# Backbone of gated FFN, S5 and LRU blocks with modulated layer norms

A Trainium2 kernel in Tile, and a series of changes to it. Each change is traced through the code, then its result is given.

`backbone` keeps the residual `r` in SBUF as eight blocks of 128 channels by 384 columns and runs `ffn`, `s5`, `ffn`, `ffn`, `lru` and `ffn` over it. The projection weights arrive by DMA in `raw` tiles, are split into `hi` and `lo` parts, and are multiplied on the TensorEngine with split activations such as `hh` and `hl` into PSUM banks. `Norm.pre` starts the next block's products early; `stats` and `spread` then give `rs` and `ms`, and `rest` normalizes `r`, writes `hh` and `hl`, and scales `r` with `lag` and `lab` for the residual. In `lru`, `gates`, `decay`, `root` and `scan` build the recurrence per block of 128 channels, and `gelu` supplies the gate in `gt`. Tile adds the semaphores and assigns the slots, while `tc.manual_schedule` fixes the order of the TensorEngine throughout and of VectorE and ScalarE in `lru`.

## The inputs

The reference program's inputs, by name, type and shape:

~~~text
x_prompt: float32 [1, 128, 1024]
x_sample: float32 [1, 256, 1024]
c: float32 [1, 1024]
state_s5: float32 [1, 1, 2, 2, 64, 64]
state_lru: float32 [1, 1, 2, 1024]
c_ctx: float32 [1024]
ada_w: float32 [2, 1024, 9216]
ada_b: float32 [2, 9216]
ln_g: float32 [2, 3, 1024]
ln_b: float32 [2, 3, 1024]
ffn_w_up: float32 [2, 2, 1024, 5632]
ffn_w_down: float32 [2, 2, 2816, 1024]
s5_w_in: float32 [1, 1024, 1024]
s5_a_re: float32 [1, 2, 64, 64]
s5_a_im: float32 [1, 2, 64, 64]
s5_log_dt: float32 [1, 2, 64]
s5_b_re: float32 [1, 64, 64, 16]
s5_b_im: float32 [1, 64, 64, 16]
s5_c_re: float32 [1, 64, 16, 64]
s5_c_im: float32 [1, 64, 16, 64]
s5_d: float32 [1, 1024]
s5_w_glu: float32 [1, 1024, 2048]
lru_w_in: float32 [1, 1024, 2048]
lru_conv_w: float32 [1, 4, 1024]
lru_conv_b: float32 [1, 1024]
lru_w_a: float32 [1, 2, 16, 64, 64]
lru_b_a: float32 [1, 2, 1024]
lru_w_x: float32 [1, 2, 16, 64, 64]
lru_b_x: float32 [1, 2, 1024]
lru_lambda: float32 [1, 2, 1024]
lru_w_out: float32 [1, 1024, 1024]
~~~

## The kernel

This version passes the check below. Parts that the changes do not touch are left out, as marked.

~~~python
from contextlib import ExitStack
import numpy as np
import concourse.bass as bass
from concourse import mybir
F32 = mybir.dt.float32
F32R = mybir.dt.float32r
I32 = mybir.dt.int32
ET = mybir.EngineType
AF = mybir.ActivationFunctionType
OP = mybir.AluOpType
PSUM = bass.MemoryType.PSUM
DRAM = bass.MemoryType.DRAM
D = 1024
NP, NS = 128, 256
N = NP + NS
KT = 8
FT = 22
ALPHA = 4.0 ** 0.25
EPS = 1e-5
Q = 8
NC_ = 49
ADA_BUFS = 3
ADA_VEC = [(0, 2, 2)] + [(1, s, kind) for s in range(3) for kind in range(3)]
NX = N + 4
CP = 64
LAG = 22
OSV = 1, 1, 1, 1, 0, 0, 0, 0
PRO = 3
AHEAD = 7
SK = 0
ADAS = 4, 2
STG = 5
COLS = ((0, NP, 0), (NP, N, 1))
def vw(t, off, dims, p0=0, np_=None):
    ps, n = t.ap[0]
    n = n if np_ is None else np_
    return bass.AP(t.tensor, t.offset + p0 * ps + off, [[ps, n]] + [list(d) for d in dims])
def backbone(ctx, tc, a, o):
    nc = tc.nc
    V, S, G, PE = nc.vector, nc.scalar, nc.gpsimd, nc.tensor
    def pool(name, bufs=1, **k):
        return ctx.enter_context(tc.tile_pool(name=name, bufs=bufs, **k))
    def phase(st, name, side="left"):
        return st.enter_context(tc.tile_pool(name=name, bufs=1, side=side, reuse_waits="tile"))
    const = pool("const")
    rawp = pool("raw", 7)
    hip = pool("hi", 5)
    lop = pool("lo", 5)
# ... lines 49 to 56 left out
    def psum():
        return mmp.tile([128, 512], F32, name="mm", tag="mm")
    def psaux():
        return aux.tile([128, 512], F32, name="aux", tag="aux")
    def wtile():
        return scr.tile([128, N], F32, name="w", tag="w", bufs=4)
    cond = const.tile([128, KT, 38], F32, name="cond")
    G.memset(cond, 0.0)
    cs = sml.tile([128, KT, 2], F32, name="cs", tag="gs")
    nc.sync.dma_start(cs, a["cond"])
    mod = {}
    for l in range(2):
        for s in range(3):
            mod[l, s] = const.tile([128, 3, KT, 2], F32, name=f"mod{l}{s}")
# ... lines 71 to 89 left out
    vec = [None] * 4
    def ada_room(pool, bufs):
        assert not any(x[2] for x in ada_loaded)
        ada_extra[:] = pool, bufs, 0
    def ada_load(cap=99, q=nc.gpsimd):
        while ada_todo and len(ada_loaded) < min(cap, ADA_BUFS + ada_extra[1]):
            extra = ada_extra[2] < ada_extra[1]
            pool = ada_extra[0] if extra else adp
            w = pool.tile([128, 4, 256], F32, name="adaw", tag="adaw", bufs=ada_extra[1] if extra else ADA_BUFS)
            ada_extra[2] += extra
            c = ada_todo.pop(0)
            l, s, group, j, kh = c
            kind, tp = group[j]
            q.dma_start(w, a["ada_w"][l, s, kind * 4 + tp, kh])
            ada_loaded.append((c, w, extra))
    def ada_fill(n=1, load=True, bank=psaux, flush=True):
        for _ in range(n):
            if not ada_loaded:
                return
            (l, s, group, j, kh), w, extra = ada_loaded.pop(0)
            ada_extra[2] -= extra
            if kh == 0:
                if flush:
                    ada_flush(bank)
                ada_acc[0] = bank()
            acc = ada_acc[0]
            for q in range(4):
                PE.matmul(acc[32 * q:32 * q + 32, :256], cond[:, kh * 4 + q, 6 - 2 * j:38 - 2 * j], w[:, q, :],
                          start=kh == 0, stop=kh == 1, tile_position=(0, 32 * q))
            if load:
                ada_load()
            if kh == 1:
                if j == 0:
                    ada_acc[1] = evp.tile([128, 256], F32, name="adae", tag="adae")
                    S.activation(ada_acc[1], acc[:, :256], AF.Copy)
                else:
                    V.tensor_tensor(ada_acc[1], ada_acc[1], acc[:, :256], op=OP.add)
                if j == len(group) - 1:
                    ada_pend.append((l, s, group, ada_acc[1]))
    def vec_pool():
        st = ExitStack()
        vec[3] = vp = phase(st, "vec")
        vec[:2] = vp.tile([128, 2, D], F32, name="cb"), adp.tile([128, 512], mybir.dt.bfloat16, name="dump", tag="adaw", bufs=ADA_BUFS)
        nc.sync.dma_start(vec[0], bass.AP(a["condr"].tensor, 0, [[0, 128], [1, 2 * D]]))
        S.activation(vec[0], vec[0], AF.Silu)
        return st
    def ada_vec():
# ... lines 137 to 141 left out
        if t == 0:
            vec[2] = vec[3].tile([128, KT, 2, 2], F32, name="part", tag="part")
# ... lines 144 to 149 left out
        if t == KT - 1:
# ... lines 151 to 153 left out
            ada_done.update((l, s, kind, tp) for tp in range(4))
    def ada_flush(bank=psaux):
        while ada_pend:
            l, s, group, ev = ada_pend.pop(0)
# ... lines 158 to 165 left out
            ada_done.update((l, s, *x) for x in group)
    def ada_need(l, s, kinds=(0, 1, 2), tps=range(4), flush=True):
        while True:
            need = [x for x in ((l, s, k, t) for k in kinds for t in tps) if x not in ada_done]
            if not need or not flush and ada_pend:
                return
            if need[0][:3] in ADA_VEC:
                ada_vec()
            elif any((l, s, *x) in need for p in ada_pend for x in p[2] if p[:2] == (l, s)) or not ada_loaded:
                ada_flush()
            else:
                ada_fill(load=ada_extra[0] is None)
                if ada_extra[0] is not None:
                    ada_load(len(ada_loaded) + len(ada_todo) - 48, q=nc.sync)
    def load_const(name):
        t = const.tile(list(a[name].shape), F32, name="c_" + name)
# ... lines 182 to 190 left out
    r = act.tile([128, KT, N], F32, name="r")
    def load_x(*ks):
        for k in ks:
            nc.sync.dma_start(r[:, k, :], a["x"][k])
    load_x(0, 1)
    zero = const.tile([1, 32], F32R, name="zero")
    G.memset(zero.bitcast(F32), 0.0)
    omean = const.tile([128, 1], F32, name="omean")
    G.memset(omean, 1.0 / D)
    hh = act.tile([128, KT, 392], F32R, name="hh")
    hl = act.tile([128, KT, 392], F32R, name="hl")
    lag = const.tile([128, 6, KT], F32, name="lag")
    lab = const.tile([128, 6, KT], F32, name="lab")
    def fetched(src, n):
        raw = rawp.tile([128, 1024], F32, name="raw", tag="raw")
        nc.sync.dma_start(raw[:, :n], src)
        return raw
    def split_raw(raw, n, E=S):
        hi = hip.tile([128, 1024], F32R, name="hi", tag="hi")
        lo = lop.tile([128, 1024], F32R, name="lo", tag="lo")
        if E is S:
            S.activation(hi[:, :n], raw[:, :n], AF.Copy)
        else:
            E.tensor_copy(hi[:, :n], raw[:, :n])
        V.tensor_tensor(lo[:, :n], raw[:, :n], hi[:, :n], op=OP.subtract)
        return hi, lo
    def stream(src, n):
        return split_raw(fetched(src, n), n)
    def mm3(ps, w, c, xh, xl, start, stop):
# ... lines 220 to 222 left out
        PE.matmul(ps, lo[:, c:c + 128], xh, start=False, stop=stop)
    def load_pairs(srcs):
        return [[stream(src[:, kh * 1024:kh * 1024 + 1024], 1024) for src in srcs] for kh in range(2)]
    def pairs(w, n, xh, xl, at={}):
        ps = [(psum(), psum()) for _ in w[0]]
        for k in range(KT):
            if k in at:
                at[k]()
            for i, t in enumerate(w[k // 4]):
                if (k, i) in at:
                    at[k, i]()
                for ag in range(2):
                    mm3(ps[i][ag][:, :n], t, k % 4 * 256 + ag * 128, xh[:, k, :n], xl[:, k, :n], k == 0, k == KT - 1)
        return ps
    def load_singles(srcs):
        return [stream(src, 1024) for src in srcs]
    def singles(w, n, xh, xl, at={}):
        ps = [psum() for _ in w]
        for k in range(KT):
            if k in at:
                at[k]()
            for i, t in enumerate(w):
                mm3(ps[i][:, :n], t, k * 128, xh[:, k, :n], xl[:, k, :n], k == 0, k == KT - 1)
        return ps
    def params(i, t0=0, t1=KT, out=None):
        m = mod[divmod(i, 3)]
        if out is None:
            out = (sml.tile([128, KT, 2], F32, name="gs", tag="gs"), sml.tile([128, KT, 2], F32, name="bs", tag="bs"))
# ... lines 251 to 263 left out
    def modulate(k, gs, bs):
        h = wtile()
        for c0, c1, g in COLS:
            S.activation(h[:, c0:c1], r[:, k, c0:c1], AF.Identity, bias=bs[:, k, g:g + 1], scale=gs[:, k, g:g + 1])
        split_act(h, k, N)
    class Norm:
        def __init__(self, i):
            self.i = i
            self.sums = (scr.tile([128, N], F32, name="sum1", tag="sum1", bufs=1),
                         scr.tile([128, N], F32, name="sum2", tag="sum2", bufs=1))
            self.last = []
            self.st = ExitStack()
            if i < 5:
# ... lines 277 to 279 left out
                self.ph = pp.tile([128, KT, NX], F32R, name="ph")
                self.pl = pp.tile([128, KT, NX], F32R, name="pl")
# ... lines 282 to 285 left out
        def add(self, m):
# ... lines 287 to 290 left out
            else:
                sq = wtile()
                S.activation(sq, r[:, m, :], AF.Square)
                if self.i == 5 and m == KT - 1:
                    self.last = [(r[:, m, :], sq)]
                    return
                V.tensor_tensor(s1, s1, r[:, m, :], op=OP.add)
                V.tensor_tensor(s2, s2, sq, op=OP.add)
            if self.i < 5:
                w = wtile()
                for c0, c1, g in COLS:
                    S.activation(w[:, c0:c1], r[:, m, c0:c1], AF.Copy, scale=self.gs[:, m, g:g + 1])
                S.activation(self.ph[:, m, :N], w, AF.Copy)
                V.tensor_tensor(self.pl[:, m, :N], w, self.ph[:, m, :N], op=OP.subtract)
        def pre(self, load, group, srcs, n, then, early):
            srcs = [srcs[j:j + n] for j in range(0, len(srcs), n)]
            w, ps = [load(srcs[0])], []
            for j in range(len(srcs)):
                if j + 1 < len(srcs):
                    w.append(load(srcs[j + 1]))
                ps = ps + group(w[j], NX, self.ph, self.pl, {0: {4: self.stats}, 1: {4: self.spread}}.get(j, {}))
            nxt = load(then)
            early(ps)
            self.rest()
            return ps, nxt
        def stats(self):
            st = psaux()
            terms = [self.sums, *self.last]
            PE.matmul(st[:, 0:6], vw(zero, 0, [[0, 128]]), zero[:, 0:6], start=True, stop=False)
            for e, t in enumerate(terms):
                for j in range(2):
                    for c in range(3):
                        PE.matmul(st[:, j * 3 + c:j * 3 + c + 1], t[j][:, 128 * c:128 * c + 128], omean,
                                  start=False, stop=e == len(terms) - 1 and (j, c) == (1, 2))
            t = lambda n, w=3: sml.tile([128, w], F32, name=n, tag=n)
            mv, t3, nv, yn = t("mv", 6), t("t3"), t("nv"), t("yn", 6)
            y3, nm = yn[:, 0:3], yn[:, 3:6]
            E = V if self.i == 5 else G
            S.activation(mv, st[:, 0:6], AF.Copy)
            E.tensor_tensor(t3, mv[:, 0:3], mv[:, 0:3], op=OP.mult)
            E.tensor_tensor(t3, mv[:, 3:6], t3, op=OP.subtract)
            E.tensor_scalar(t3, t3, 0.0, EPS, op0=OP.max, op1=OP.add)
            E.tensor_scalar(nv, t3, -0.5, None, op0=OP.mult)
            E.tensor_scalar(y3.bitcast(I32), t3.bitcast(I32), -0.5, float(0x5F3759DF), op0=OP.mult, op1=OP.add)
            for _ in range(3):
                E.tensor_tensor(t3, y3, y3, op=OP.mult)
                E.tensor_tensor(t3, t3, nv, op=OP.mult)
                if E is V:
                    V.scalar_tensor_tensor(y3, t3, 1.5, y3, op0=OP.add, op1=OP.mult)
                    continue
                E.tensor_scalar(t3, t3, 1.5, None, op0=OP.add)
                E.tensor_tensor(y3, t3, y3, op=OP.mult)
            E.tensor_scalar(nm, mv[:, 0:3], -1.0, None, op0=OP.mult)
            E.tensor_tensor(nm, nm, y3, op=OP.mult)
            hi, lo = (sml.tile([128, 6], F32R, name=n, tag=n) for n in ("sthi", "stlo"))
            E.tensor_copy(hi, yn)
            E.tensor_tensor(lo, yn, hi, op=OP.subtract)
            self.stat = hi, lo
        def spread(self):
            self.rs = scr.tile([128, N], F32, name="rs", tag="rs", bufs=1)
            self.ms = scr.tile([128, N], F32, name="ms", tag="ms", bufs=1)
            for j, dst in enumerate((self.rs, self.ms)):
                ps = psaux()
                for c in range(3):
                    for e, v in enumerate(self.stat):
                        PE.matmul(ps[:, c * 128:c * 128 + 128], vw(v, 3 * j + c, [[0, 128]]), identr,
                                  start=e == 0, stop=e == 1)
                S.activation(dst, ps[:, :N], AF.Copy)
        def rest(self):
            i = self.i
            for k in range(KT):
                V.tensor_tensor(r[:, k, :], r[:, k, :], self.rs, op=OP.mult)
                V.tensor_tensor(r[:, k, :], r[:, k, :], self.ms, op=OP.add)
                modulate(k, self.gs, self.bs)
                G.tensor_scalar(r[:, k, :], r[:, k, :], lag[:, i, k:k + 1], lab[:, i, k:k + 1],
                                op0=OP.mult, op1=OP.add)
        def final(self):
            i = self.i
            on = {k: G if k in (2, 5) else V for k in range(KT)}
            scale = lambda k: on[k].tensor_tensor(r[:, k, :], r[:, k, :], self.rs, op=OP.mult)
            with tc.manual_schedule(engines={ET.DVE, ET.Activation, ET.Pool}):
                scale(0)
                scale(2)
                scale(1)
                for k in (0, 1, 3, 2, 4, 6, 5, 7):
                    if k > 2:
                        scale(k)
                    on[k].tensor_tensor(r[:, k, :], r[:, k, :], self.ms, op=OP.add)
                    S.activation(r[:, k, :], r[:, k, :], AF.Identity, bias=ln_b[:, i, k:k + 1],
                                 scale=ln_g[:, i, k:k + 1])
                    nc.sync.dma_start(o["y"][k], r[:, k, :])
        def apply(self, ps):
            gw = sml.tile([128, 4], F32, name="gw", tag="gw", bufs=4)
            V.tensor_copy(gw, ps[:, N:NX])
            t = wtile()
            V.tensor_tensor(t, ps[:, :N], self.rs, op=OP.mult)
            for c0, c1, g in COLS:
                V.scalar_tensor_tensor(t[:, c0:c1], self.ms[:, c0:c1], gw[:, g:g + 1], t[:, c0:c1],
                                       op0=OP.mult, op1=OP.add)
            return t, (gw[:, 2:3], gw[:, 3:4])
        def close(self):
            self.st.close()
    def ffn(i, splits, prev, side, before_last=None, first=None):
# ... lines 394 to 396 left out
        gate = sml.tile([128, KT, 2], F32, name="gate", tag="gate")
        nf0 = sum(splits[:1])
        zs = []
        def finish(z):
            zh = zp.tile([128, N], F32R, name="zh", tag="zh", bufs=max(splits))
            zl = zp.tile([128, N], F32R, name="zl", tag="zl", bufs=max(splits))
# ... lines 403 to 405 left out
        def evac(pa, pg):
            sl = scr.tile([128, N], F32, name="sl", tag="sl")
            z = wtile()
            S.activation(sl, pg[:, :N], AF.Silu)
            V.tensor_tensor(z, sl, pa[:, :N], op=OP.mult)
            finish(z)
        def evac_pre(pa, pg):
            sl = scr.tile([128, N], F32, name="sl", tag="sl")
            tg, bg = prev.apply(pg)
            ta, ba = prev.apply(pa)
            for c0, c1, g in COLS:
                S.activation(sl[:, c0:c1], tg[:, c0:c1], AF.Silu, bias=bg[g])
            for c0, c1, g in COLS:
                V.scalar_tensor_tensor(ta[:, c0:c1], ta[:, c0:c1], ba[g], sl[:, c0:c1], op0=OP.add, op1=OP.mult)
            finish(ta)
        with ExitStack() as st:
            f0 = 0
            up = lambda f: a["up"][l, s, f]
            for si, nf in enumerate(splits):
                zs.clear()
                f = f0
                if si == 0:
                    if prev is None:
                        f = 3
                        pss = first(lambda kh: [stream(up(j)[:, kh * 1024:kh * 1024 + 1024], 1024) for j in range(f)])
                        zp = phase(st, f"z{i}")
                        for ps in pss:
                            evac(*ps)
                    else:
                        zp = phase(st, f"z{i}")
                        f = 3
                        pss, w = prev.pre(load_pairs, pairs, [up(j) for j in range(f)], 1, [up(f)],
                                          lambda pss: evac_pre(*pss[0]))
                        for ps in pss[1:]:
                            evac_pre(*ps)
                        prev.close()
                        evac(*pairs(w, N, hh, hl)[0])
                        f += 1
                while f < f0 + nf:
                    w = load_pairs([up(f)])
                    if not ada_loaded:
                        ada_load(q=nc.sync)
                    evac(*pairs(w, N, hh, hl, {k: side for k in (0, 2, 4, 6)[:SK if i and f + 1 == f0 + nf else 4]})[0])
                    f += 1
                if si == 0:
                    ada_need(l, s3)
                    G.tensor_scalar(gate, mod[l, s3][:, 2], 0.5, None, op0=OP.mult)
                if si == last:
                    if before_last is not None:
                        before_last()
                    norm = Norm(i)
                for m in range(KT):
                    ps = psum()
                    ws = [stream(a["down"][l, s, m, :, (f0 + k0) * 128:(f0 + min(k0 + 8, nf)) * 128],
                                 (min(k0 + 8, nf) - k0) * 128) for k0 in range(0, nf, 8)]
                    for k in range(nf):
# ... lines 462 to 471 left out
    etd = dram.tile([16, 128, 1024], F32, name="etd")
    gd = dram.tile([16, 128, 1024], F32, name="gd")
    kd = dram.tile([2048, 240], F32, name="kd")
    td = dram.tile([128, 64, 128], F32, name="td")
    ud = dram.tile([KT, Q, 16, 8, NC_], F32, name="ud")
    yd = dram.tile([KT, Q, 16, 8, NC_], F32, name="yd")
    a8 = const.tile([128, 2, 2, 64], F32, name="a8")
    PI2 = (1.5703125, 4.837512969970703125e-4, 7.54978995489188e-8)
    MAGIC = 12582912.0
# ... lines 481 to 497 left out
    def s5_tables(gp_):
        par = gp_.tile([128, 192], F32, name="s5par")
        nc.sync.dma_start(par, a["s5a"])
        dsk = gp_.tile([128, 16], F32, name="s5dsk")
        nc.sync.dma_start(dsk, a["s5d"])
        mask = gp_.tile([128, 16], F32, name="s5mask")
        nc.sync.dma_start(mask, a["s5mask"])
        are, aim, ldt = par[:, 0:64], par[:, 64:128], par[:, 128:192]
        dt, mag, ang, kq, rr, z, sn, cs, t0, t1 = [gp_.tile([128, 64], F32, name=f"s5t{j}") for j in range(10)]
# ... lines 507 to 544 left out
        pw = gp_.tile([128, 2, 9, 64], F32, name="s5pw", tag="gch", bufs=2)
# ... lines 546 to 550 left out
        tp = gp_.tile([128, 2, 640], F32, name="s5tp")
        tq = gp_.tile([128, 640], F32, name="s5tq")
# ... lines 553 to 560 left out
        for h in (1, 2, 4):
            P = lambda ri, e: vw(pw, ri * 576 + e * 64, [[64, h], [1, 64]])
            B = lambda ri: vw(pw, ri * 576 + h * 64, [[0, h], [1, 64]])
# ... lines 564 to 582 left out
        pe = gp_.tile([128, 2, 8, 64], F32, name="s5pe")
        pg = gp_.tile([128, 2, 10, 64], F32, name="s5pg")
# ... lines 585 to 592 left out
        def build_e(ch):
            g0 = ch * 4
            bc = gp_.tile([128, 4, 64], F32, name="s5bc", tag="bc", bufs=2)
            nc.sync.dma_start(bc, a["s5bc"][ch])
            ncr = gp_.tile([128, 64], F32, name="s5ncr", tag="ncr")
            V.tensor_scalar(ncr, bc[:, 2, :], -1.0, None, op0=OP.mult)
            bb = gp_.tile([128, 2, 80], F32, name="s5bb", tag="bb", bufs=2)
# ... lines 600 to 604 left out
            E = gp_.tile([128, 4, 2, 128], F32, name="s5E", tag="ech")
# ... lines 606 to 610 left out
        def build_g(ch, bc, ncr):
            g0 = ch * 4
            Gt = gp_.tile([128, 4, 2, 160], F32, name="s5G", tag="gch", bufs=2)
# ... lines 614 to 626 left out
        def store_e(ch, E):
            eo = gp_.tile([128, 1024], F32, name="s5eo", tag="eo")
# ... lines 629 to 635 left out
        def taps(ch, bb, Gt):
            kx = (psum(), psum())
            for ri in range(2):
                for d in range(2):
                    for q in range(4):
                        PE.matmul(kx[d][32 * q:32 * q + 32, 0:128], bb[64 * d:64 * d + 64, ri, q * 16:q * 16 + 32],
                                  Gt[64 * d:64 * d + 64, q, ri, 32 * d:32 * d + 128],
                                  start=ri == 0, stop=ri == 1, tile_position=(64 * d, 32 * q))
            ks = gp_.tile([128, 240], F32, name="s5ks", tag="ks")
            S.activation(ks[:, 0:128], kx[1][:, 0:128], AF.Copy)
            S.activation(ks[:, 128:240], kx[0][:, 16:128], AF.Copy)
            V.tensor_tensor(ks[:, 112:128], ks[:, 112:128], kx[0][:, 0:16], op=OP.add)
            V.scalar_tensor_tensor(ks[:, 112:128], mask, dsk[:, ch:ch + 1], ks[:, 112:128], op0=OP.mult, op1=OP.add)
            nc.gpsimd.dma_start(kd[ch * 128:ch * 128 + 128], ks)
# ... lines 650 to 667 left out
    gen = [None]
    def beside(slots, n, soon=0, nvec=0):
        c = [0, 0]
        n += nvec
        def side():
            c[0] += 1
            if gen[0] is None and c[0] > slots:
                return
            if c[1] < n and (c[0] * n >= (c[1] + 1) * slots or c[1] < soon and c[0] % 2 == 0):
                c[1] += 1
                (ada_vec if c[1] <= nvec else ada_fill)()
            elif gen[0] is not None:
                with tc.high_priority(offset=-120):
                    next(gen[0], None)
        return side
    est = ExitStack()
    early = []
    def s5(i, prev):
        l, s3 = divmod(i, 3)
        with ExitStack() as st:
            sa = phase(st, "s5a")
            Ut = sa.tile([128, 64 * NC_ + 16], F32, name="s5U")
            G.memset(Ut[:, 64 * NC_:], 0.0)
            U = Ut[:, :64 * NC_].rearrange("p (g c) -> p g c", c=NC_)
            ucols = lambda g, w=CP: Ut[:, g * NC_:g * NC_ + w]
            def stage():
                return sa.tile([128, Q, NC_], F32, name="s5stg", tag="stg", bufs=STG)
            by_channel = lambda d, m: d[m].rearrange("t j g c -> (j g) t c")
            by_place = lambda d, m: d[m].rearrange("t j g c -> (t j) (g c)")
            sin = lambda m: a["s5in"][m // 2, :, (m % 2) * 1024:(m % 2) * 1024 + 1024]
            def proj(ms, ps, pre):
                for m, p in zip(ms, ps):
                    stg = stage()
                    G.memset(stg[:, :, 16:17], 0.0)
                    if pre:
                        t, b = prev.apply(p)
                    else:
                        t, b = p, (0.0, None)
                    inp = t[:, 0:128].rearrange("p (c t) -> p t c", t=Q)
                    ins = t[:, 128:384].rearrange("p (c t) -> p t c", t=Q)
                    V.tensor_scalar(stg[:, :, 0:16], inp, b[0], None, op0=OP.add)
                    if pre:
                        S.activation(stg[:, :, 17:49], ins, AF.Identity, bias=b[1])
                    else:
                        S.activation(stg[:, :, 17:49], ins, AF.Copy)
                    nc.scalar.dma_start(by_channel(ud, m), stg)
            def place(ms):
                for m in ms:
                    nc.gpsimd.dma_start(U[:, m * 8:m * 8 + 8, :].rearrange("p g c -> p (g c)"), by_place(ud, m))
            ps, nxt = prev.pre(load_singles, singles, [sin(j) for j in range(6)], 2, [sin(6), sin(7)],
                               lambda ps: proj(range(3), ps, True))
            proj((3,), ps[3:4], True)
            prev.close()
            with ExitStack() as st2:
                sp = phase(st2, "s5b")
                init = sp.tile([128, 128], F32, name="s5init")
                nc.gpsimd.dma_start(init, a["s5s0"])
                sb = sp.tile([128, 50, 2, 64], F32, name="s5sb")
                G.memset(sb[:, 0], 0.0)
                def on_act(o, i):
                    S.activation(o, i, AF.Copy)
                def inputs(b):
                    if b < 4:
                        et = early[b]
                    else:
                        et = rawp.tile([128, 1024], F32, name="raw", tag="raw")
# ... lines 734 to 747 left out
                def steps(E, g0, n):
                    for k in range(32):
                        f0, ns = (k, 2) if k < 16 else (17 + k, 1)
                        av = lambda j: vw(a8, j * 128 + g0, [[0, ns], [64, 2], [1, n]])
                        sv = lambda o, d: vw(sb, f0 * 128 + g0 + o, [[17 * 128, ns], [d, 2], [1, n]])
                        new = wtile if E is V else (lambda: sp.tile([128, 4 * n], F32, name="s5p", tag="p", bufs=2))
                        p1, p2 = (vw(new(), 0, [[2 * n, ns], [n, 2], [1, n]]) for _ in range(2))
                        yield E.tensor_tensor(p1, av(0), sv(0, 64), op=OP.mult)
                        yield E.tensor_tensor(p2, av(1), sv(64, -64), op=OP.mult)
                        yield E.tensor_tensor(sv(128, 64), sv(128, 64), p1, op=OP.add)
                        yield E.tensor_tensor(sv(128, 64), sv(128, 64), p2, op=OP.add)
                al = {}
                def al_tiles():
                    for m in range(8):
                        p_, tag = ((hip, "hi"), (lop, "lo"))[m % 2]
                        al[m] = p_.tile([128, 1024], F32R, name="al", tag=tag).bitcast(F32)
# ... lines 764 to 768 left out
                def direct(m):
                    py = psum() if m < 6 else psaux()
                    tt = rawp.tile([128, 1024], F32, name="raw", tag="raw")
                    nc.sync.dma_start(tt.rearrange("p (g c) -> p g c", c=128), td[:, m * 8:m * 8 + 8, :])
                    PE.matmul(py, vw(zero, 0, [[0, 128]]), vw(zero, 0, [[0, 512]]), start=True, stop=False)
                    for g in range(8):
                        PE.matmul(twice(py, g, NC_), tt[:, g * 128:g * 128 + 128],
                                  vw(Ut, (m * 8 + g) * NC_, [[0, 2], [1, NC_]]), start=False, stop=False)
                    return py
                def outputs(m, py, gt):
                    for g in range(8):
                        for ri in range(2):
                            c0 = ((g % 4) * 2 + ri) * 128
                            PE.matmul(twice(py, g, NC_), gt[g // 4][:, c0:c0 + 128],
                                      vw(al[m], (ri * 8 + g) * NC_, [[0, 2], [1, NC_]]), start=False,
                                      stop=g == 7 and ri == 1)
                    Y = sp.tile([128, 8, NC_], F32, name="s5Y", tag="Y", bufs=3)
                    S.activation(Y, vw(py, 0, [[NC_, 8], [1, NC_]]), AF.Gelu_apprx_tanh)
                    nc.scalar.dma_start(by_place(yd, m), Y.rearrange("p g c -> p (g c)"))
                def fetch(m):
                    yc = stage()
                    nc.sync.dma_start(yc, by_channel(yd, m))
                    return yc.rearrange("p t c -> p (t c)")
                with tc.manual_schedule(engines={ET.Pool}):
                    proj((4, 5), ps[4:], True)
                    place(range(4))
                    proj((6, 7), singles(nxt, N, hh, hl), False)
                    al_tiles()
                    place(range(4, 8))
                    with tc.manual_schedule(engines={ET.DVE, ET.Activation, ET.SP}):
                        py, yc = {}, {}
                        def first_part(m):
                            align(on_act, m, 0, 34, 0, 1, 0)
                            align(on_act, m, 0, 16, 15, -1, 1)
# ... lines 803 to 806 left out
                        def split(m, e):
                            if e == 0:
                                S.activation(hh[:, m, :392], yc[m], AF.Copy)
                            else:
                                V.tensor_tensor(hl[:, m, :392], yc[m], hh[:, m, :392], op=OP.subtract)
                        blocks = ((V, 0, 24), (G, 24, 16), (V, 40, 24))
                        for b in range(16):
# ... lines 814 to 817 left out
                                    on_act(part(sb, 17 * 128), part(init, 0))
                        for m in range(8):
                            py[m] = direct(m)
                        ada_room(early[4], 4)
                        ada_load(6, nc.sync)
                        first, second, third = (steps(*x) for x in blocks)
                        for j in range(128 + 4 * LAG):
# ... lines 825 to 828 left out
                        for _ in second:
                            pass
                        f, s_, y = first_part, second_part, lambda m: outputs(m, py[m], ws[2 * m:2 * m + 2])
                        glu = [a["s5glu"][m, :, kh * 1024:kh * 1024 + 1024] for kh in range(2) for m in range(3)]
                        ahead = [gd[m] for m in range(16)] + glu
# ... lines 834 to 861 left out
        with ExitStack() as st:
            sg_ = phase(st, "s5g")
            norm = None
            def evac(m, pa, pg):
                sg = sg_.tile([128, 392], F32, name="sg", tag="sg", bufs=2)
                S.activation(sg, pg[:, :392], AF.Sigmoid)
                V.tensor_tensor(sg, sg, pa[:, :392], op=OP.mult)
                for c0, cn, k0, g in ((0, 16, 0, 0), (128, 32, 17, 1)):
                    rv = vw(r, m * N + c0, [[Q, cn], [1, Q]])
                    V.scalar_tensor_tensor(rv, vw(sg, k0, [[1, cn], [NC_, Q]]), gate[:, m, g:g + 1], rv,
                                           op0=OP.mult, op1=OP.add)
# ... lines 873 to 890 left out
    def lru_params():
        lp = phase(lst, "lrup", side="right")
        par = lp.tile([128, 4, 2, KT], F32, name="lpar")
        nc.sync.dma_start(par, a["lrupar"])
        cw = lp.tile([128, 5, KT], F32, name="lcw")
        nc.sync.dma_start(cw, a["lruconv"])
        lam = par[:, 0]
        t = [lp.tile([128, 2, KT], F32, name=f"lt{j}") for j in range(4)]
        s4, n8 = lp.tile([128, 2, KT], F32, name="ls4"), lp.tile([128, 2, KT], F32, name="ln8")
# ... lines 900 to 916 left out
    def lru(i, prev):
# ... lines 918 to 922 left out
        xc = la.tile([128, KT, N], F32, name="lxc")
        gt = la.tile([128, KT, N], F32, name="lgt")
        fin = la.tile([128, 2, KT], F32, name="lfin")
        lin = lambda m: a["lruin"][m // 2, :, (m % 2) * 1024:(m % 2) * 1024 + 1024]
        lout = lambda m: a["lruout"][m // 2, :, (m % 2) * 1024:(m % 2) * 1024 + 1024]
        def conv(m, t, b=None):
            if b is not None:
                for c0, c1, g in COLS:
                    S.activation(t[:, c0:c1], t[:, c0:c1], AF.Identity, bias=b[g])
            S.activation(xc[:, m], t[:, :N], AF.Identity, bias=cw[:, 4, m:m + 1], scale=cw[:, 2, m:m + 1])
        def taps(m, t):
            x = xc[:, m]
            for k in (0, 1, 3):
                for c0, c1, _ in COLS:
                    lo, hi = c0 + max(0, 2 - k), c1 - max(0, k - 2)
                    V.scalar_tensor_tensor(x[:, lo:hi], t[:, lo + k - 2:hi + k - 2], cw[:, k, m:m + 1], x[:, lo:hi],
                                           op0=OP.mult, op1=OP.add)
        R, GI, W, LW = {}, {}, {}, {}
        def gate_weights(m):
            LW[m] = rawp.tile([128, 2, 2, 2, 128], F32, name="raw", tag="raw")
            nc.sync.dma_start(LW[m], a["lruw"][m])
        def gates(mm):
            for d in range(2):
                R[mm, d] = lb.tile([128, N], F32, name="lR", tag="lR", bufs=11)
                GI[mm, d] = lb.tile([128, N], F32, name="lG", tag="lG", bufs=11)
                for ax, (dst, bias) in enumerate(((R[mm, d], ba), (GI[mm, d], bx))):
                    ps = psum()
                    PE.matmul(ps[:, :N], LW[mm // 2][:, mm % 2, d, ax, :], xc[:, mm], start=True, stop=True)
                    S.activation(dst, ps[:, :N], AF.Sigmoid, bias=bias[:, d, mm:mm + 1])
            for d in range(2):
                G.tensor_tensor(GI[mm, d], GI[mm, d], xc[:, mm], op=OP.mult)
        def decay(mm):
            for d in range(2):
                W[mm, d] = lb.tile([128, N], F32, name="lW", tag="lW", bufs=5) if d else xc[:, mm]
                A = R[mm, d]
                S.activation(W[mm, d], A, AF.Tanh, scale=s4[:, d, mm:mm + 1])
            for d in range(2):
                A = R[mm, d]
                S.activation(A, A, AF.Exp, scale=n8[:, d, mm:mm + 1])
        def root(mm):
            for d in range(2):
                S.activation(W[mm, d], W[mm, d], AF.Sqrt)
        def scan(mm):
            w, A, B = ([x[mm, d] for d in range(2)] for x in (W, R, GI))
            for d in range(2):
                V.scalar_tensor_tensor(w[d], A[d], 1.0, w[d], op0=OP.add, op1=OP.mult)
            for d in range(2):
                V.tensor_tensor(B[d], B[d], w[d], op=OP.mult)
            for c0, c1, g in COLS:
                for d in range(2):
                    h = h0[:, d, mm:mm + 1] if g else 0.0
                    q = (lambda x: x[:, c0:c1]) if d == 0 else (lambda x: vw(x, c1 - 1, [[-1, c1 - c0]]))
                    V.tensor_tensor_scan(q(w[d]), q(A[d]), q(B[d]), h, op0=OP.mult, op1=OP.add)
            for d in range(2):
                e = NP - 1 if d == 0 else 0
                G.tensor_copy(fin[:, d, mm:mm + 1], w[d][:, e:e + 1])
            V.tensor_tensor(w[0], w[0], w[1], op=OP.add)
            V.tensor_tensor(gt[:, mm, :], gt[:, mm, :], w[0], op=OP.mult)
        def out_split(mm):
            if OSV[mm]:
                V.tensor_copy(hh[:, mm, :N], gt[:, mm, :])
                V.tensor_tensor(hl[:, mm, :N], gt[:, mm, :], hh[:, mm, :N], op=OP.subtract)
            else:
                split_act(gt[:, mm, :], mm, N)
        def gelu(m0, ps):
            for j, p in enumerate(ps):
                S.activation(gt[:, m0 - 8 + j, :], p[:, :N], AF.Gelu_apprx_tanh)
        def two(raws, E=G):
            return [split_raw(x, 1024, E) for x in raws]
        ps, w = prev.pre(load_singles, singles, [lin(j) for j in range(4)], 2, [lin(j) for j in range(4, 8)],
                          lambda ps: None)
        raw = lambda m: fetched(lin(m) if m < 16 else lout(m - 16), 1024)
        prod = lambda w: singles(w, N, hh, hl)
        with tc.manual_schedule(engines={ET.DVE, ET.Activation}):
            ps45 = prod(w[:2])
            gate_weights(0)
            gate_weights(1)
            r8 = [raw(8), raw(9)]
            x = {j: prev.apply(ps[j]) for j in range(2)}
            conv(0, *x[0])
            conv(1, *x[1])
            taps(0, x[0][0])
            x[2] = prev.apply(ps[2])
            taps(1, x[1][0])
            conv(2, *x[2])
            ps67 = prod(w[2:])
            w8 = two(r8)
            r10 = [raw(10)]
            x[3] = prev.apply(ps[3])
            conv(3, *x[3])
            taps(2, x[2][0])
            taps(3, x[3][0])
            prev.close()
            lb = phase(st, "lrub")
            r10.append(raw(11))
            for j in range(2):
                conv(4 + j, ps45[j])
            for j in range(2):
                taps(4 + j, ps45[j])
            gelu(8, prod(w8))
            for j in range(2):
                conv(6 + j, ps67[j])
            w10 = two(r10)
            gates(0)
            gates(1)
            for j in range(2):
                taps(6 + j, ps67[j])
            gate_weights(2)
            r12 = [raw(12), raw(13)]
            p10 = prod(w10)
            w12 = two(r12)
            decay(0)
            decay(1)
            root(0)
            root(1)
            for mm in (2, 3, 4):
                gates(mm)
            scan(0)
            scan(1)
            r14 = [raw(14), raw(15)]
            r16 = [raw(16)]
            gate_weights(3)
            p12 = prod(w12)
            w14 = two(r14)
            p14 = prod(w14)
            w16 = two(r16, V)
            for mm in (2, 3, 4):
                decay(mm)
            for mm in (2, 3, 4):
                root(mm)
            gelu(10, p10)
            gelu(12, p12)
            out_split(0)
            out_split(1)
            gates(5)
            gates(6)
            scan(2)
            gates(7)
            r16 = [raw(j) for j in range(17, 20)]
            scan(3)
            w16 += two(r16[:2], V)
            out_split(2)
            scan(4)
            for mm in (5, 6, 7):
                decay(mm)
            for mm in (5, 6, 7):
                root(mm)
            gelu(14, p14)
            out_split(3)
            w16 += two(r16[2:])
            out_split(4)
            for mm in (5, 6, 7):
                scan(mm)
                out_split(mm)
        nc.sync.dma_start(o["lru"], fin)
        st.close()
        lst.close()
        gate = mod[l, s3][:, 2]
        ada_need(l, s3)
        norm = None
        ws = [w16, load_singles([lout(4)])]
        for m0, n in ((0, 4), (4, 1), (5, 1), (6, 1), (7, 1)):
            psm = singles(ws.pop(0), N, hh, hl)
            if m0 + n < 7:
                ws.append(load_singles([lout(m0 + n + 1)]))
            if norm is None:
                norm = Norm(i)
            for j, ps in enumerate(psm):
                m = m0 + j
                for c0, c1, g in COLS:
                    V.scalar_tensor_tensor(r[:, m, c0:c1], ps[:, c0:c1], gate[:, m, g:g + 1], r[:, m, c0:c1],
                                           op0=OP.mult, op1=OP.add)
                norm.add(m)
        return norm
    gst = ExitStack()
    def gen_done():
# ... lines 1099 to 1103 left out
        for b in range(4):
            early.append(ep.tile([128, 1024], F32, name="s5e", tag="adaw", bufs=4))
# ... lines 1106 to 1122 left out
    def first(load):
# ... lines 1124 to 1135 left out
        eye = scr.tile([128, N], F32, name="eye", tag="rs", bufs=1)[:, :128]
# ... lines 1137 to 1143 left out
    identr = const.tile([128, 128], F32R, name="ident")
    ident = identr.bitcast(F32)
    ln_g = const.tile([128, 6, KT], F32, name="c_ln_g")
    ln_b = const.tile([128, 6, KT], F32, name="c_ln_b")
    with tc.manual_schedule(engines={ET.PE}):
        gen[0] = s5_tables(phase(gst, "s5gen", side="right"))
        norm = ffn(0, (8, 7, 7), None, beside(125, 42, 9), gen_done, first)
        V.tensor_scalar(lag, ln_g, ALPHA, None, op0=OP.mult)
        V.tensor_scalar(lab, ln_b, ALPHA, None, op0=OP.mult)
        norm = s5(1, norm)
        with vec_pool():
            norm = ffn(2, (11, 11), norm, beside(112 + 2 * SK, 0, 0, 34))
            norm = ffn(3, (11, 11), norm, beside(112 + 2 * SK, 0, 0, len(vec_todo) - KT), lru_params)
        norm = lru(4, norm)
        with vec_pool():
            norm = ffn(5, (11, 11), norm, beside(30, 0, 0, KT))
        norm.stats()
        norm.spread()
        norm.final()
def _layout(inp):
    f = lambda k: np.asarray(inp[k])
    A = {}
# ... lines 1166 to 1219 left out
_OUTS = {"y": (KT, 128, N), "s5": (128, 2, 64), "lru": (128, 2, KT)}
def kernel(**inputs):
# ... lines 1222 to 1226 left out
    a = {k[3:]: nc.dram_tensor(k, v.shape, F32, kind="ExternalInput").ap() for k, v in arrays.items()}
    o = {k: nc.dram_tensor("out_" + k, s, F32, kind="ExternalOutput").ap() for k, s in _OUTS.items()}
# ... lines 1229 to 1239 left out
~~~

## The check

Each version is built for the chip and then run in the instruction-level simulator with its race detector on. The run must end, and the outputs must be finite and agree with the reference within bounds. A version can fail by a data race (a PSUM bank conflict among them), a semaphore race, a deadlock, NaN or inf, wrong values, a read of memory that it has not written, or a refusal by the build. The simulator fills memory that was never written with NaN and refuses most reads of bytes that still belong to an earlier tile. Tile gives a tile its slot at its first write; tiles of one tag take their slots in the order in which the code first writes them, while other ready work may be reordered; a deadlock over slots is found when the kernel is built.

## Change 1, to the kernel above

~~~diff
--- before.py
+++ after.py
@@ -962,7 +962,7 @@
         def root(mm):
             for d in range(2):
                 S.activation(W[mm, d], W[mm, d], AF.Sqrt)
-        def scan(mm):
+        def scan(mm, E=V):
             w, A, B = ([x[mm, d] for d in range(2)] for x in (W, R, GI))
             for d in range(2):
                 V.scalar_tensor_tensor(w[d], A[d], 1.0, w[d], op0=OP.add, op1=OP.mult)
@@ -976,8 +976,8 @@
             for d in range(2):
                 e = NP - 1 if d == 0 else 0
                 G.tensor_copy(fin[:, d, mm:mm + 1], w[d][:, e:e + 1])
-            V.tensor_tensor(w[0], w[0], w[1], op=OP.add)
-            V.tensor_tensor(gt[:, mm, :], gt[:, mm, :], w[0], op=OP.mult)
+            E.tensor_tensor(w[0], w[0], w[1], op=OP.add)
+            E.tensor_tensor(gt[:, mm, :], gt[:, mm, :], w[0], op=OP.mult)
         def out_split(mm):
             if OSV[mm]:
                 V.tensor_copy(hh[:, mm, :N], gt[:, mm, :])
@@ -1025,55 +1025,63 @@
             w10 = two(r10)
             gates(0)
             gates(1)
+            ada_fill(2)
             for j in range(2):
                 taps(6 + j, ps67[j])
-            gate_weights(2)
+            gates(2)
+            gates(3)
             r12 = [raw(12), raw(13)]
             p10 = prod(w10)
             w12 = two(r12)
-            decay(0)
-            decay(1)
-            root(0)
-            root(1)
-            for mm in (2, 3, 4):
-                gates(mm)
-            scan(0)
-            scan(1)
+            for mm in range(4):
+                decay(mm)
             r14 = [raw(14), raw(15)]
             r16 = [raw(16)]
+            gate_weights(2)
             gate_weights(3)
             p12 = prod(w12)
             w14 = two(r14)
-            p14 = prod(w14)
             w16 = two(r16, V)
-            for mm in (2, 3, 4):
-                decay(mm)
-            for mm in (2, 3, 4):
-                root(mm)
+            root(0)
+            scan(0)
+            root(1)
+            scan(1)
+            root(2)
+            root(3)
             gelu(10, p10)
             gelu(12, p12)
+            scan(2)
+            gates(4)
+            gates(5)
+            ada_fill(2)
+            r16 = [raw(j) for j in range(17, 20)]
+            gates(6)
+            gates(7)
+            scan(3)
+            p14 = prod(w14)
+            w16 += two(r16[:2], V)
+            decay(4)
             out_split(0)
             out_split(1)
-            gates(5)
-            gates(6)
-            scan(2)
-            gates(7)
-            r16 = [raw(j) for j in range(17, 20)]
-            scan(3)
-            w16 += two(r16[:2], V)
+            decay(5)
             out_split(2)
-            scan(4)
-            for mm in (5, 6, 7):
-                decay(mm)
-            for mm in (5, 6, 7):
-                root(mm)
+            out_split(3)
+            decay(6)
+            decay(7)
+            root(4)
+            root(5)
+            root(6)
+            root(7)
             gelu(14, p14)
-            out_split(3)
             w16 += two(r16[2:])
+            scan(4, G)
+            scan(5, G)
             out_split(4)
-            for mm in (5, 6, 7):
-                scan(mm)
-                out_split(mm)
+            scan(6, G)
+            out_split(5)
+            scan(7)
+            out_split(6)
+            out_split(7)
         nc.sync.dma_start(o["lru"], fin)
         st.close()
         lst.close()
@@ -1082,7 +1090,7 @@
         norm = None
         ws = [w16, load_singles([lout(4)])]
         for m0, n in ((0, 4), (4, 1), (5, 1), (6, 1), (7, 1)):
-            psm = singles(ws.pop(0), N, hh, hl)
+            psm = singles(ws.pop(0), N, hh, hl, {} if m0 else {k: lambda: ada_fill(2, bank=psum) for k in (0, 2, 5, 6)})
             if m0 + n < 7:
                 ws.append(load_singles([lout(m0 + n + 1)]))
             if norm is None:
~~~

This change reorders the `gates`, `decay`, `root`, `scan` and `out_split` calls in `lru`, puts the last two operations of scans 4 to 6 on GpSimd, and adds `ada_fill` calls there and in the output projection. Two things are to be checked: whether every `lR`, `lG` and `lW` slot is free when the new order reuses it, and whether each `ada_fill` call has valid weights and a free accumulator bank.

`lR` and `lG` have 11 slots each, and `gates(0)` to `gates(3)` fill 8. `scan(mm)` is the last reader of `R[mm, d]` and `GI[mm, d]`. Scans 0, 1 and 2 stand before `gates(4)` and return 6 slots, while the 16th tile needs 5 returned. Scan 2 waits on `root(2)` and `gelu(10, p10)`, which ScalarE has before the sigmoids of `gates(4)`, so no wait closes a circle. `lW` has 5 slots for 8 tiles; scans 0 to 3 return 4 before `decay(4)`, and 3 are needed. Every reused slot is free.

`ada_fill` takes `w` from `ada_loaded`, where `ada_load` appends it after `q.dma_start`, so Tile orders the matmul behind the DMA; an empty list meets `return`. It asks for a bank only at `kh == 0`. Inside the schedule that is `psaux`, freed by the read into `ada_acc[1]` at `kh == 1`, while `gates` and `prod` use `psum`. In the projection `bank=psum` meets four `psm` banks; `direct` keeps six `psum()` tiles alive at once, so two remain. Weights and bank are valid.

Verdict: it passes the check.

Result: the version passed the check.

## Change 2, to the kernel above

~~~diff
--- before.py
+++ after.py
@@ -357,13 +357,14 @@
                                   start=e == 0, stop=e == 1)
                 S.activation(dst, ps[:, :N], AF.Copy)
         def rest(self):
-            i = self.i
             for k in range(KT):
                 V.tensor_tensor(r[:, k, :], r[:, k, :], self.rs, op=OP.mult)
                 V.tensor_tensor(r[:, k, :], r[:, k, :], self.ms, op=OP.add)
                 modulate(k, self.gs, self.bs)
-                G.tensor_scalar(r[:, k, :], r[:, k, :], lag[:, i, k:k + 1], lab[:, i, k:k + 1],
-                                op0=OP.mult, op1=OP.add)
+        def carry(self, ks):
+            for k in ks:
+                S.activation(r[:, k, :], r[:, k, :], AF.Identity, bias=lab[:, self.i, k:k + 1],
+                             scale=lag[:, self.i, k:k + 1])
         def final(self):
             i = self.i
             on = {k: G if k in (2, 5) else V for k in range(KT)}
@@ -446,6 +447,8 @@
                     if not ada_loaded:
                         ada_load(q=nc.sync)
                     evac(*pairs(w, N, hh, hl, {k: side for k in (0, 2, 4, 6)[:SK if i and f + 1 == f0 + nf else 4]})[0])
+                    if prev is not None and si == 0:
+                        prev.carry((f - 4,) if f < 10 else (6, 7))
                     f += 1
                 if si == 0:
                     ada_need(l, s3)
@@ -818,6 +821,7 @@
                                     on_act(part(sb, 17 * 128), part(init, 0))
                         for m in range(8):
                             py[m] = direct(m)
+                        prev.carry(range(KT))
                         ada_room(early[4], 4)
                         ada_load(6, nc.sync)
                         first, second, third = (steps(*x) for x in blocks)
@@ -941,12 +945,12 @@
         def gate_weights(m):
             LW[m] = rawp.tile([128, 2, 2, 2, 128], F32, name="raw", tag="raw")
             nc.sync.dma_start(LW[m], a["lruw"][m])
-        def gates(mm):
+        def gates(mm, bank=psum):
             for d in range(2):
                 R[mm, d] = lb.tile([128, N], F32, name="lR", tag="lR", bufs=11)
                 GI[mm, d] = lb.tile([128, N], F32, name="lG", tag="lG", bufs=11)
                 for ax, (dst, bias) in enumerate(((R[mm, d], ba), (GI[mm, d], bx))):
-                    ps = psum()
+                    ps = bank()
                     PE.matmul(ps[:, :N], LW[mm // 2][:, mm % 2, d, ax, :], xc[:, mm], start=True, stop=True)
                     S.activation(dst, ps[:, :N], AF.Sigmoid, bias=bias[:, d, mm:mm + 1])
             for d in range(2):
@@ -1010,33 +1014,34 @@
             r10 = [raw(10)]
             x[3] = prev.apply(ps[3])
             conv(3, *x[3])
-            taps(2, x[2][0])
-            taps(3, x[3][0])
             prev.close()
             lb = phase(st, "lrub")
             r10.append(raw(11))
             for j in range(2):
                 conv(4 + j, ps45[j])
+            gates(0, psaux)
+            gates(1, psaux)
+            for j in range(2, 4):
+                taps(j, x[j][0])
             for j in range(2):
                 taps(4 + j, ps45[j])
-            gelu(8, prod(w8))
+            p8 = prod(w8)
             for j in range(2):
                 conv(6 + j, ps67[j])
             w10 = two(r10)
-            gates(0)
-            gates(1)
+            decay(0)
+            decay(1)
+            root(0)
+            root(1)
             for j in range(2):
                 taps(6 + j, ps67[j])
             gate_weights(2)
             r12 = [raw(12), raw(13)]
             p10 = prod(w10)
+            gelu(8, p8)
             w12 = two(r12)
-            decay(0)
-            decay(1)
-            root(0)
-            root(1)
             for mm in (2, 3, 4):
-                gates(mm)
+                gates(mm, psaux)
             scan(0)
             scan(1)
             r14 = [raw(14), raw(15)]
@@ -1044,36 +1049,38 @@
             gate_weights(3)
             p12 = prod(w12)
             w14 = two(r14)
-            p14 = prod(w14)
-            w16 = two(r16, V)
             for mm in (2, 3, 4):
                 decay(mm)
             for mm in (2, 3, 4):
                 root(mm)
+            w16 = two(r16, V)
+            scan(2)
             gelu(10, p10)
             gelu(12, p12)
-            out_split(0)
-            out_split(1)
-            gates(5)
-            gates(6)
-            scan(2)
-            gates(7)
             r16 = [raw(j) for j in range(17, 20)]
+            gates(5, psaux)
+            gates(6, psaux)
             scan(3)
-            w16 += two(r16[:2], V)
-            out_split(2)
+            gates(7, psaux)
+            p14 = prod(w14)
             scan(4)
+            w16 += two(r16[:2])
             for mm in (5, 6, 7):
                 decay(mm)
             for mm in (5, 6, 7):
                 root(mm)
-            gelu(14, p14)
+            out_split(0)
+            out_split(1)
+            out_split(2)
             out_split(3)
             w16 += two(r16[2:])
+            gelu(14, p14)
+            prev.carry(range(4))
             out_split(4)
             for mm in (5, 6, 7):
                 scan(mm)
                 out_split(mm)
+                prev.carry({5: (4, 5), 6: (6, 7)}.get(mm, ()))
         nc.sync.dma_start(o["lru"], fin)
         st.close()
         lst.close()
~~~

This change moves the `r` scaling into `carry` on ScalarE, lets `gates` take `psaux` banks, and reorders `lru`, with `scan(2)` placed between `two(r16, V)` and `gelu(10, p10)`. Two things are to be checked: whether each `gt[:, mm, :]` holds its gelu result when `scan(mm)` multiplies it, and whether every `mm` and `aux` bank is released before the fixed engine orders need it again.

`gelu(m0, ps)` writes `gt[:, m0 - 8 + j, :]`, so blocks 0 and 1 come from `gelu(8, p8)` and blocks 2 and 3 from `gelu(10, p10)`. `scan(mm)` ends with `V.tensor_tensor(gt[:, mm, :], gt[:, mm, :], w[0], op=OP.mult)`, which reads its block. `scan(0)` and `scan(1)` stand after `gelu(8, p8)`. `scan(2)` stands after `w16 = two(r16, V)` and before `gelu(10, p10)`. Tile builds its waits from the order of the code, so this read has no earlier write of `gt[:, 2, :]` to wait for; the gelu becomes a later writer that waits for the scan.

The banks give no circle: each `psaux` tile of `gates` is freed by its own Sigmoid, and `p8`, `p10`, `p12` and `p14` hold two `mm` banks each until their `gelu`. The run therefore reaches `scan(2)` and reads 384 columns of `gt` that nothing has written in this tile. A chip would be wrong too, since `gelu(10, p10)` would then overwrite the product.

Verdict: it reads memory that it has not written, or goes out of bounds.

Result: the version read memory that it had not written, or went out of bounds.

~~~text
RuntimeError: Attempt to read data for sbuf tensor lgt_12201 (id: 1772) accessed memory that's potentially conflicting with
  - zh_11301 (line 402, 
~~~

## Change 3, to the kernel above

~~~diff
--- before.py
+++ after.py
@@ -357,13 +357,14 @@
                                   start=e == 0, stop=e == 1)
                 S.activation(dst, ps[:, :N], AF.Copy)
         def rest(self):
-            i = self.i
             for k in range(KT):
                 V.tensor_tensor(r[:, k, :], r[:, k, :], self.rs, op=OP.mult)
                 V.tensor_tensor(r[:, k, :], r[:, k, :], self.ms, op=OP.add)
                 modulate(k, self.gs, self.bs)
-                G.tensor_scalar(r[:, k, :], r[:, k, :], lag[:, i, k:k + 1], lab[:, i, k:k + 1],
-                                op0=OP.mult, op1=OP.add)
+        def carry(self, ks):
+            for k in ks:
+                S.activation(r[:, k, :], r[:, k, :], AF.Identity, bias=lab[:, self.i, k:k + 1],
+                             scale=lag[:, self.i, k:k + 1])
         def final(self):
             i = self.i
             on = {k: G if k in (2, 5) else V for k in range(KT)}
@@ -446,6 +447,8 @@
                     if not ada_loaded:
                         ada_load(q=nc.sync)
                     evac(*pairs(w, N, hh, hl, {k: side for k in (0, 2, 4, 6)[:SK if i and f + 1 == f0 + nf else 4]})[0])
+                    if prev is not None and si == 0:
+                        prev.carry((f - 4,) if f < 10 else (6, 7))
                     f += 1
                 if si == 0:
                     ada_need(l, s3)
@@ -818,6 +821,7 @@
                                     on_act(part(sb, 17 * 128), part(init, 0))
                         for m in range(8):
                             py[m] = direct(m)
+                        prev.carry(range(KT))
                         ada_room(early[4], 4)
                         ada_load(6, nc.sync)
                         first, second, third = (steps(*x) for x in blocks)
@@ -941,12 +945,12 @@
         def gate_weights(m):
             LW[m] = rawp.tile([128, 2, 2, 2, 128], F32, name="raw", tag="raw")
             nc.sync.dma_start(LW[m], a["lruw"][m])
-        def gates(mm):
+        def gates(mm, bank=psum):
             for d in range(2):
                 R[mm, d] = lb.tile([128, N], F32, name="lR", tag="lR", bufs=11)
                 GI[mm, d] = lb.tile([128, N], F32, name="lG", tag="lG", bufs=11)
                 for ax, (dst, bias) in enumerate(((R[mm, d], ba), (GI[mm, d], bx))):
-                    ps = psum()
+                    ps = bank()
                     PE.matmul(ps[:, :N], LW[mm // 2][:, mm % 2, d, ax, :], xc[:, mm], start=True, stop=True)
                     S.activation(dst, ps[:, :N], AF.Sigmoid, bias=bias[:, d, mm:mm + 1])
             for d in range(2):
@@ -1010,33 +1014,34 @@
             r10 = [raw(10)]
             x[3] = prev.apply(ps[3])
             conv(3, *x[3])
-            taps(2, x[2][0])
-            taps(3, x[3][0])
             prev.close()
             lb = phase(st, "lrub")
             r10.append(raw(11))
             for j in range(2):
                 conv(4 + j, ps45[j])
+            gates(0, psaux)
+            gates(1, psaux)
+            for j in range(2, 4):
+                taps(j, x[j][0])
             for j in range(2):
                 taps(4 + j, ps45[j])
-            gelu(8, prod(w8))
+            p8 = prod(w8)
             for j in range(2):
                 conv(6 + j, ps67[j])
             w10 = two(r10)
-            gates(0)
-            gates(1)
+            decay(0)
+            decay(1)
+            root(0)
+            root(1)
             for j in range(2):
                 taps(6 + j, ps67[j])
             gate_weights(2)
             r12 = [raw(12), raw(13)]
             p10 = prod(w10)
+            gelu(8, p8)
             w12 = two(r12)
-            decay(0)
-            decay(1)
-            root(0)
-            root(1)
             for mm in (2, 3, 4):
-                gates(mm)
+                gates(mm, psaux)
             scan(0)
             scan(1)
             r14 = [raw(14), raw(15)]
@@ -1044,36 +1049,38 @@
             gate_weights(3)
             p12 = prod(w12)
             w14 = two(r14)
-            p14 = prod(w14)
-            w16 = two(r16, V)
             for mm in (2, 3, 4):
                 decay(mm)
             for mm in (2, 3, 4):
                 root(mm)
+            w16 = two(r16, V)
             gelu(10, p10)
             gelu(12, p12)
-            out_split(0)
-            out_split(1)
-            gates(5)
-            gates(6)
             scan(2)
-            gates(7)
             r16 = [raw(j) for j in range(17, 20)]
+            gates(5, psaux)
+            gates(6, psaux)
             scan(3)
-            w16 += two(r16[:2], V)
-            out_split(2)
+            gates(7, psaux)
+            p14 = prod(w14)
             scan(4)
+            w16 += two(r16[:2])
             for mm in (5, 6, 7):
                 decay(mm)
             for mm in (5, 6, 7):
                 root(mm)
-            gelu(14, p14)
+            out_split(0)
+            out_split(1)
+            out_split(2)
             out_split(3)
             w16 += two(r16[2:])
+            gelu(14, p14)
+            prev.carry(range(4))
             out_split(4)
             for mm in (5, 6, 7):
                 scan(mm)
                 out_split(mm)
+                prev.carry({5: (4, 5), 6: (6, 7)}.get(mm, ()))
         nc.sync.dma_start(o["lru"], fin)
         st.close()
         lst.close()
~~~

This change moves the `r` scaling into `carry` on ScalarE, lets `gates` take `psaux` banks, and reorders `lru`, with `scan(2)` placed after `gelu(12, p12)`. Two things are to be checked: whether the `mm`, `aux`, `lR` and `lG` slots are released in time under the fixed engine orders, and whether each `gt[:, mm, :]` holds its gelu result when `scan(mm)` multiplies it.

`direct` keeps six `psum()` and two `psaux()` tiles alive, all 8 banks that the Trainium skill's PSUM page gives. `prod(w8)` meets `ps45` and `ps67` in four `mm` banks and takes the two that `apply` on `ps[2]` and `ps[3]` freed. `taps` on 4 to 7 frees those four for `p10` and `p12`, and `gelu(8, p8)` frees a pair for `p14`. Each `psaux` tile is freed by its Sigmoid. `lR` and `lG` have 11 slots: gates 0 to 4 fill 10, gates 5 to 7 need 5 returned, and scans 0 to 2, earlier in the code, return 6. Those scans wait on `root` and `gelu` calls that ScalarE has before `gates(5, psaux)`. The slots are released in time.

`gelu(m0, ps)` writes blocks `m0 - 8 + j`. `gelu(8, p8)` stands before scans 0 and 1, `gelu(10, p10)` before scans 2 and 3, `gelu(12, p12)` before scans 4 and 5, and `gelu(14, p14)` before scans 6 and 7. Every `scan` multiplies a finished gelu.

Verdict: it passes the check.

Result: the version passed the check.

## Change 4, on top of change 3

~~~diff
--- before.py
+++ after.py
@@ -1038,10 +1038,13 @@
             gate_weights(2)
             r12 = [raw(12), raw(13)]
             p10 = prod(w10)
-            gelu(8, p8)
             w12 = two(r12)
+            decay(0)
+            decay(1)
+            root(0)
+            root(1)
             for mm in (2, 3, 4):
-                gates(mm, psaux)
+                gates(mm)
             scan(0)
             scan(1)
             r14 = [raw(14), raw(15)]
~~~

In `lru`, this change replaces `gelu(8, p8)` after `p10` with `decay` and `root` calls for 0 and 1 after `w12`, and gives gates 2 to 4 `psum` banks. Two things are to be checked: whether `R[mm, d]` holds the gate's sigmoid whenever `decay(mm)` reads it, and whether `gt[:, 0, :]` and `gt[:, 1, :]` are written before `scan(0)` and `scan(1)` read them.

The version it starts from already calls `decay(0)`, `decay(1)`, `root(0)` and `root(1)` after `w10 = two(r10)`. `decay` ends with `S.activation(A, A, AF.Exp, ...)` in place on `R[mm, d]`. The second `decay(0)` and `decay(1)` therefore read an exponential where the sigmoid stood, and both Tanh and Exp come out wrong. These bytes are written, so the reads are legal, and the fault would show only in the final values.

`gelu(8, p8)` was the call that writes `gt[:, 0, :]` and `gt[:, 1, :]`, since `gelu` stores to block `m0 - 8 + j`. The remaining calls, with 10, 12 and 14, write blocks 2 to 7. `scan(0)` follows the gates of 2 to 4 and ends with `V.tensor_tensor(gt[:, mm, :], gt[:, mm, :], w[0], op=OP.mult)`. Its read of block 0 has no writer before it, and the simulator stops there, ahead of any comparison of values. On a chip the gate of blocks 0 and 1 would be leftover bytes, so the harm is real.

Verdict: it reads memory that it has not written, or goes out of bounds.

Result: the version read memory that it had not written, or went out of bounds.

~~~text
RuntimeError: Attempt to read data for sbuf tensor lgt_12201 (id: 1772) accessed memory that's potentially conflicting with
  - zh_11453 (line 402, 
~~~
